# Finer split of the third gate/up weight chunk in the first FFN, two more load semaphores, and a reordered first-norm prologue on the Scalar and Vector engines

A Trainium2 kernel in raw Bass, reviewed for correctness before it was run.

## The reference

~~~python
import jax, jax.numpy as jnp
from jax import lax
import numpy as np
D_MODEL = 1024
BATCH = 1
SEQ = 256
DEPTH = 2
ATT_HEADS = 4
D_ATT = D_MODEL // 2
ATT_DV = D_ATT // ATT_HEADS
ATT_DK = ATT_DV // 2
CC_CH = D_MODEL // 4
CC_GROUPS = 4
CC_K = 31
SC_CH = D_MODEL // 4
SC_K = 3
D_MIX = D_ATT + CC_CH + SC_CH
Q_COLS = ATT_HEADS * 2 * ATT_DK
K_COLS = ATT_HEADS * 2 * ATT_DK
V_COLS = ATT_HEADS * ATT_DV
CC_COLS = 2 * CC_CH
SC_COLS = 3 * SC_CH
D_IN = Q_COLS + K_COLS + V_COLS + CC_COLS + SC_COLS
D_FF = ((8 * D_MODEL // 3 + 255) // 256) * 256
MEM_LEN = 256
XA_HEADS = 4
XA_HD = D_MODEL // XA_HEADS
Q_BLOCK = 128
EPS = 1e-6
kernel_name = "hymba_style_diffattn_conformer_shortconv_hybrid"
def rms_norm(x, g):
    xf = x.astype(jnp.float32)
    y = xf * lax.rsqrt(jnp.mean(xf * xf, axis=-1, keepdims=True) + EPS)
    return (y * g.astype(jnp.float32)).astype(x.dtype)
def layer_norm(x, g, b):
    xf = x.astype(jnp.float32)
    mu = jnp.mean(xf, axis=-1, keepdims=True)
    var = jnp.mean(jnp.square(xf - mu), axis=-1, keepdims=True)
    y = (xf - mu) * lax.rsqrt(var + EPS)
    return (y * g.astype(jnp.float32) + b.astype(jnp.float32)).astype(x.dtype)
def swiglu(h, w_gate, w_up, w_down):
    return (jax.nn.silu(h @ w_gate) * (h @ w_up)) @ w_down
def causal_depthwise_conv(u, w):
    k_w, c = w.shape
    return lax.conv_general_dilated(
        u, w[:, None, :].astype(u.dtype), window_strides=(1,), padding=[(k_w - 1, 0)],
        dimension_numbers=("NWC", "WIO", "NWC"), feature_group_count=c)
def diff_attention(q, k, v, lam, slopes):
    b, t = q.shape[0], q.shape[1]
    n_blocks = t // Q_BLOCK
    kpos = jnp.arange(t)
    scale = ATT_DK ** -0.5
    def block(i):
        start = i * Q_BLOCK
        qb = lax.dynamic_slice_in_dim(q, start, Q_BLOCK, axis=1)
        s = jnp.einsum("bqhcd,bkhcd->bhcqk", qb, k).astype(jnp.float32) * scale
        dist = (start + jnp.arange(Q_BLOCK))[:, None] - kpos[None, :]
        bias = -slopes[:, None, None] * dist.astype(jnp.float32)[None]
        s = jnp.where((dist >= 0)[None, None, None], s + bias[None, :, None], -jnp.inf)
        p = jax.nn.softmax(s, axis=-1)
        a = p[:, :, 0] - lam * p[:, :, 1]
        return jnp.einsum("bhqk,bkhd->bqhd", a.astype(v.dtype), v)
    out = lax.map(block, jnp.arange(n_blocks))
    return jnp.moveaxis(out, 0, 1).reshape(b, t, ATT_HEADS, ATT_DV)
def setup_inputs(seed: int = 0) -> dict:
    key = jax.random.key(seed)
    ks = iter(jax.random.split(key, 40))
    def nrm(shape, scale):
        return jax.random.normal(next(ks), shape, jnp.float32) * scale
    def gain(shape):
        return 1.0 + nrm(shape, 0.02)
    L, D, F = DEPTH, D_MODEL, D_FF
    return {
        "x": nrm((BATCH, SEQ, D), 1.0),
        "mem": nrm((BATCH, MEM_LEN, D), 1.0),
        "ffn1_norm": gain((L, D)),
        "ffn1_w_gate": nrm((L, D, F), D ** -0.5),
        "ffn1_w_up": nrm((L, D, F), D ** -0.5),
        "ffn1_w_down": nrm((L, F, D), F ** -0.5),
        "mix_norm": gain((L, D)),
        "w_in": nrm((L, D, D_IN), D ** -0.5),
        "lam_q1": nrm((L, ATT_DK), 0.1),
        "lam_k1": nrm((L, ATT_DK), 0.1),
        "lam_q2": nrm((L, ATT_DK), 0.1),
        "lam_k2": nrm((L, ATT_DK), 0.1),
        "diff_subln": gain((L, ATT_DV)),
        "cc_dw": nrm((L, CC_K, CC_CH), CC_K ** -0.5),
        "cc_dw_b": nrm((L, CC_CH), 0.01),
        "cc_ln_g": gain((L, CC_CH)),
        "cc_ln_b": nrm((L, CC_CH), 0.01),
        "sc_dw": nrm((L, SC_K, SC_CH), SC_K ** -0.5),
        "w_out": nrm((L, D_MIX, D), D_MIX ** -0.5),
        "xa_norm": gain((L, D)),
        "mem_norm": gain((L, D)),
        "xa_wq": nrm((L, D, XA_HEADS * XA_HD), D ** -0.5),
        "xa_wkv": nrm((L, D, 2 * XA_HEADS * XA_HD), D ** -0.5),
        "xa_wo": nrm((L, XA_HEADS * XA_HD, D), D ** -0.5),
        "ffn2_norm": gain((L, D)),
        "ffn2_w_gate": nrm((L, D, F), D ** -0.5),
        "ffn2_w_up": nrm((L, D, F), D ** -0.5),
        "ffn2_w_down": nrm((L, F, D), F ** -0.5),
        "final_norm": gain((D,)),
    }
def reference(x, mem, ffn1_norm, ffn1_w_gate, ffn1_w_up, ffn1_w_down, mix_norm, w_in,
              lam_q1, lam_k1, lam_q2, lam_k2, diff_subln, cc_dw, cc_dw_b, cc_ln_g, cc_ln_b,
              sc_dw, w_out, xa_norm, mem_norm, xa_wq, xa_wkv, xa_wo, ffn2_norm, ffn2_w_gate,
              ffn2_w_up, ffn2_w_down, final_norm):
    b, t, _ = x.shape
    slopes = 2.0 ** (-8.0 * jnp.arange(1, ATT_HEADS + 1, dtype=jnp.float32) / ATT_HEADS)
    for l in range(DEPTH):
        x = x + 0.5 * swiglu(rms_norm(x, ffn1_norm[l]), ffn1_w_gate[l], ffn1_w_up[l], ffn1_w_down[l])
        z = rms_norm(x, mix_norm[l]) @ w_in[l]
        zq, zk, zv, zc, zs = jnp.split(
            z, np.cumsum([Q_COLS, K_COLS, V_COLS, CC_COLS])[:].tolist(), axis=-1)
        lam_init = 0.8 - 0.6 * float(np.exp(-0.3 * l))
        lam = (jnp.exp(jnp.sum(lam_q1[l].astype(jnp.float32) * lam_k1[l].astype(jnp.float32)))
               - jnp.exp(jnp.sum(lam_q2[l].astype(jnp.float32) * lam_k2[l].astype(jnp.float32)))
               + lam_init)
        q = zq.reshape(b, t, ATT_HEADS, 2, ATT_DK)
        k = zk.reshape(b, t, ATT_HEADS, 2, ATT_DK)
        v = zv.reshape(b, t, ATT_HEADS, ATT_DV)
        o_att = diff_attention(q, k, v, lam, slopes)
        o_att = (rms_norm(o_att, diff_subln[l]) * (1.0 - lam_init)).reshape(b, t, D_ATT)
        ca, cg = jnp.split(zc, 2, axis=-1)
        u = ca * jax.nn.sigmoid(cg)
        u = causal_depthwise_conv(u, cc_dw[l]) + cc_dw_b[l]
        o_cc = jax.nn.silu(layer_norm(u, cc_ln_g[l], cc_ln_b[l]))
        gb, gc, hs = jnp.split(zs, 3, axis=-1)
        o_sc = gb * causal_depthwise_conv(gc * hs, sc_dw[l])
        x = x + jnp.concatenate([o_att, o_cc, o_sc], axis=-1) @ w_out[l]
        hq = (rms_norm(x, xa_norm[l]) @ xa_wq[l]).reshape(b, t, XA_HEADS, XA_HD)
        kv = rms_norm(mem, mem_norm[l]) @ xa_wkv[l]
        mk, mv = jnp.split(kv.reshape(b, MEM_LEN, 2, XA_HEADS, XA_HD), 2, axis=2)
        mk, mv = mk[:, :, 0], mv[:, :, 0]
        s = jnp.einsum("bqhd,bmhd->bhqm", hq, mk).astype(jnp.float32) * (XA_HD ** -0.5)
        p = jax.nn.softmax(s, axis=-1).astype(mv.dtype)
        o = jnp.einsum("bhqm,bmhd->bqhd", p, mv).reshape(b, t, XA_HEADS * XA_HD)
        x = x + o @ xa_wo[l]
        x = x + 0.5 * swiglu(rms_norm(x, ffn2_norm[l]), ffn2_w_gate[l], ffn2_w_up[l], ffn2_w_down[l])
    return rms_norm(x, final_norm)
_drawn_inputs = setup_inputs
def setup_inputs(seed=0):
    import zlib
    import numpy as np
    out = dict(_drawn_inputs(seed))
    spreads = {}
    factors = {'ffn1_norm': 3.739,
     'lam_q1': 3.103,
     'lam_k2': 2.801,
     'diff_subln': 4.854,
     'cc_dw_b': 7.347,
     'cc_ln_g': 6.607,
     'cc_ln_b': 8.0,
     'xa_norm': 8.0,
     'mem_norm': 8.0,
     'ffn2_norm': 6.05,
     'final_norm': 2.745}
    for name, (base, spread) in spreads.items():
        noise = np.random.default_rng([zlib.crc32(name.encode()), seed]).standard_normal(out[name].shape)
        drawn = base * np.exp(spread * noise) if base else spread * noise
        out[name] = __import__('jax').numpy.asarray(drawn.astype(out[name].dtype))
    for name, factor in factors.items():
        out[name] = (out[name] * factor).astype(out[name].dtype)
    return out
~~~

## The kernel before

This version passed the check below.

Parts that the change does not touch are left out, as marked.

~~~python
from contextlib import ExitStack
import concourse.bass as bass
from concourse import mybir
F32 = mybir.dt.float32
F32R = mybir.dt.float32r
BF16 = mybir.dt.bfloat16
ALU = mybir.AluOpType
ACT = mybir.ActivationFunctionType
AX_X = mybir.AxisListType.X
P = 128
EPS = 1e-6
NORMS = ("ffn1_norm", "mix_norm", "xa_norm", "ffn2_norm", "mem_norm")
D, T, L, F = 1024, 256, 2, 2816
HEADS, DK, DV = 4, 64, 128
CC, KC, KS = 256, 31, 3
XH, XD = 4, 256
KD = D // P
TT = T // P
N = 512
CF = P
STEPS = F // CF
LAST = STEPS - 1
BLOCK = 2048
RING = 3 * BLOCK
LOADS = 12
SLOTS_H = 4
OUT_ORDER = (3, 2, 0, 1)
AHEAD = 0
PIECES = ((0, 4),)
FFN_BLOCKS = 3 * STEPS
MIDDLE = 11 + 8 + 4 + 4 + 4
NB = 2 * FFN_BLOCKS + MIDDLE
NIN, NKV, NOUT, NQ, NO = 13, 8, 4, 6, 4
def head_parts(q):
    return ((0, 1), (1, 2), (2, 4), (4, 6), (6, 8)) if q == 0 else ((0, 4), (4, 8))
def late_parts(l, f, c):
    return ((0, 4), (4, 8)) if (l, f) == (0, 0) and c in (2, 3) else ((0, 8),)
def layer_blocks(l):
    def ffn(f):
        stage = f"ffn{f + 1}"
        for ks in head_parts(4 * l + 3 * f):
            for c in range(2):
                yield (stage, ("gu", c) + ks), 256 * (ks[1] - ks[0])
        for c in range(2, STEPS):
            for ks in late_parts(l, f, c):
                yield (stage, ("gu", c) + ks), 256 * (ks[1] - ks[0])
            if c < STEPS - 2:
                yield (stage, ("down", c - 2)), D
        for c in range(STEPS - 4, STEPS - 2):
            yield (stage, ("down", c)), D
        yield (stage, ("last",)), 2 * D
    yield from ffn(0)
    for stage, n in (("in", NIN), ("kv", NKV), ("out", NOUT), ("q", NQ), ("o", NO)):
        for i in range(n):
            yield (stage, i), BLOCK // 2 if stage in ("in", "q") and i < 4 else BLOCK
    yield from ffn(1)
RING_BLOCKS = [((l,) + name, width) for l in range(L) for name, width in layer_blocks(l)]
INDEX = {name: i for i, (name, width) in enumerate(RING_BLOCKS)}
def ring_places():
    place, before, at = [], [], 0
    for i, (_, w) in enumerate(RING_BLOCKS):
        at = 0 if at + w > RING else at
        same = [j for j in range(i) if place[j] < at + w and at < place[j] + RING_BLOCKS[j][1]]
        place.append(at)
        before.append(max(same) + 1 if same else 0)
        at += w
    return place, before
PLACE, BEFORE = ring_places()
A_PAIR = (1, 0, 2, 3)
A_CC, A_SC, A_ATT = 0, 2, 4
C_GAIN = 0
C_SUB = C_GAIN + 8 * len(NORMS)
C_CCW = C_SUB + 1
C_CCB = C_CCW + 2 * KC
C_LNG = C_CCB + 2
C_LNB = C_LNG + 2
C_SCW = C_LNB + 2
C_LAM = C_SCW + 2 * KS
C_INIT = C_LAM + 4 * DK
C_REST = C_INIT + 1
NPAR = C_REST + 1
K_ID = 0
K_MEAN = K_ID + P
K_DIST = K_MEAN + P
NCONST = K_DIST + TT * T
MASKED = 1e38
class Signals:
    def __init__(self, sem, events):
        self.sem, self.order, self.n, self.next = sem, {e: i for i, e in enumerate(events)}, len(events), 0
        assert len(self.order) == self.n
    def one(self, event):
        assert self.order[event] == self.next % self.n, event
        self.next += 1
        return 1
    def at(self, layer, event):
        return layer * self.n + self.order[event] + 1
def hymba_kernel(nc, x_d, mem_d, memT_d, w_d, par_d, const_d, fin_d, out_d):
    ctx = ExitStack()
    with ctx:
        def sb(name, shape, dt=F32):
            return ctx.enter_context(nc.sbuf_tensor(name, shape, dt))
        def sem(name):
            return ctx.enter_context(nc.semaphore(name))
        def overlay(first, second):
            with nc.sbuf_tensor(*first) as early:
                pass
            return early, ctx.enter_context(nc.sbuf_tensor(*second))
# ... lines 108 to 141 left out
        tail = scratch[:, 0:2 * T].rearrange("p (b t) -> p b t", b=2)
        gu = scratch[:, 2 * T:4 * T].rearrange("p (b t) -> p b t", b=2)
        sg = scratch[:, 4 * T:5 * T]
        hT = scratch[:, 5 * T:6 * T]
# ... lines 146 to 184 left out
        GG = ctx.enter_context(nc.psum_tensor("G", [P, 4, N], F32))
        G = [GG[:, i, :] for i in range(4)]
        DB = [ctx.enter_context(nc.psum_tensor(f"D{i}", [P, N], F32)) for i in range(4)]
# ... lines 188 to 196 left out
        s_out = sem("out_stored")
        w_in = [sem(f"w_loaded{i}") for i in range(LOADS)]
        s_hi = sem("w_hi_ready")
        s_lo = sem("w_lo_ready")
# ... lines 201 to 212 left out
        s_alo = sem("a_lo_ready")
        s_ssq = sem("ssq_ready")
        s_first = sem("first_tile_squares_ready")
        s_rinv = sem("rinv_ready")
# ... lines 217 to 241 left out
        att_pe = signals("att_pe", ["qT0", "qT1", "kT0", "kT1", "S0", "S1"] + [
            f"{e}{u + d}" for u in units for e, d in (("pv", -1), ("aT", 0), ("S", 2))
            if 0 <= u + d < len(units) and f"{e}{u + d}" != "pv7"] + ["pv7", "oT0", "oT1"])
        att_act = signals("att_act", ["q", "qT", "k", "kT", "v", "elam", "exp0"] + [
            e for u in units for e in
# ... lines 247 to 256 left out
        SCALE = DK ** -0.5
        XSCALE = XD ** -0.5
        SLOPES = [2.0 ** (-8.0 * (h + 1) / HEADS) for h in range(HEADS)]
        def part(i):
            return slice(PLACE[i], PLACE[i] + RING_BLOCKS[i][1])
        def heads(l, stage):
            return [i for i, ((bl, bs, n), _) in enumerate(RING_BLOCKS)
                    if (bl, bs) == (l, stage) and (n in (0, 1, 2, 3) if stage in ("in", "q") else n[0] == "gu" and n[1] < 2)]
        def after_ffn(l, f):
            return heads(l, "in") if f == 0 else heads(l + 1, "ffn1") if l + 1 < L else []
        def last_of(l, stage):
            n = {"ffn1": ("last",), "ffn2": ("last",), "out": NOUT - 1, "o": NO - 1}[stage]
            return INDEX[l, stage, n]
        LAST_STAGES = ("ffn1", "out", "o", "ffn2")
        FACTORS = (0.5, 1.0, 1.0, 0.5)
        ENDS = ((0, 0, N), (0, N, D), (1, 0, N), (1, N, D))
        def gu_end(l, f, c):
            ks = head_parts(4 * l + 3 * f)[-1] if c < 2 else late_parts(l, f, c)[-1]
            return INDEX[l, f"ffn{f + 1}", ("gu", c) + ks] + 1
        def chunk(l, f, c):
            return 2 * STEPS * l + STEPS * f + c + 1
# ... lines 278 to 291 left out
        STORED = ((0, 0, N), (0, N, D), (1, 0, 3 * P), (1, 3 * P, D))
# ... lines 293 to 299 left out
        XA_S = (DB[0], DB[1], G[2], G[3])
        XA_PT = (DB[2], DB[3], G[0], G[1])
        XA_O = G
        block = ctx.enter_context(nc.Block())
        @block.sync
        def _(sp):
            def source(i):
                (l, stage, n), w = RING_BLOCKS[i]
                if stage[:3] != "ffn":
                    at = l * NB + FFN_BLOCKS + {"in": 0, "kv": 11, "out": 19, "q": 23, "o": 27}[stage]
                    at, start = (at + n, 0) if stage not in ("in", "q") else (
                        (at + n // 2, n % 2 * w) if n < 4 else (at + n - 2, 0))
                    return w_d[at:at + 1].rearrange("a p n -> p a n")[:, :, start:start + w]
                base = l * NB + (0 if stage == "ffn1" else FFN_BLOCKS + MIDDLE)
                if n[0] == "gu":
                    at, (k0, k1) = base + (3 * n[1] - 1 if n[1] else 0) + n[2] // 4, n[2:]
                    if k1 - k0 == 8:
# ... lines 317 to 324 left out
            def load(i):
# ... lines 326 to 328 left out
                n = src.shape[1]
                sp.dma_start(w_raw[:, part(i)].rearrange("p (a n) -> p a n", a=n), src).then_inc(w_in[i % LOADS], 16)
            def load_par(l):
                if l:
# ... lines 333 to 337 left out
            for i, ((l, stage, n), _) in enumerate(RING_BLOCKS):
# ... lines 339 to 341 left out
                if i == 9:
                    sp.dma_start(const[:, K_MEAN:K_DIST], const_d[:, K_MEAN:K_DIST]).then_inc(s_mean, 16)
                if (l, stage, n) == (0, "ffn1", ("down", 0)):
                    load_par(0)
                if (stage, n) == ("ffn1", ("down", 4)):
                    sp.dma_start(m_raw[:, :, :], memT_d).then_inc(s_mraw, 16)
                if (l, stage, n) == (0, "ffn1", ("down", 5)):
                    sp.dma_start(vx[:, :, :], mem_d.rearrange("(t p) n -> p t n", p=P)).then_inc(s_mem, 16)
                if (stage, n) == ("ffn2", ("down", 4)) and l + 1 < L:
                    load_par(l + 1)
            sp.dma_start(fing, fin_d).then_inc(s_fing, 16)
# ... lines 353 to 358 left out
        def _(pool):
# ... lines 360 to 375 left out
            def norm(l, phase):
                pool.wait_ge(s_ssq, l * 4 + phase + 1)
                if (l, phase) == (0, 0):
                    pool.wait_ge(s_first, 2)
# ... lines 380 to 389 left out
                norm(l, 1)
                for t in range(TT):
                    squares = (att_act, att_dve)[t]
                    pool.wait_ge(squares.sem, squares.at(l, f"sso{t}"))
                    nc.gpsimd.tensor_tensor(varo[:, t, :], sso[:, t, :], over_dv[:, 0:HEADS], ALU.mult)
                    pool.drain()
                    rsqrt(ro[:, t, :], varo[:, t, :], varo[:, t, :], HEADS
                          ).then_inc(att_pool.sem, att_pool.one(f"ro{t}"))
                norm(l, 2)
                norm(l, 3)
        @block.scalar
        def _(act):
            A = nc.scalar.activation
            def split_block(i):
                if BEFORE[i]:
                    act.wait_ge(s_blk, BEFORE[i])
                act.wait_ge(w_in[i % LOADS], 16 * (i // LOADS + 1))
                A(w_hi[:, part(i)], w_raw[:, part(i)], ACT.Copy).then_inc(s_hi, 1)
            def split(l, stage, n):
                split_block(INDEX[l, stage, n] if stage[:3] == "ffn" else INDEX[l, stage, 0] + n)
            def a_hi_part(q, ks):
                for k in ks:
                    act.wait_ge(s_xT, 8 * q + k + 1)
                    if q == 0 and k >= 4:
                        act.wait_ge(s_alo, k - 3)
                    elif k >= 6:
                        act.wait_ge(s_alo, 8 * q + k - 1)
                    A(a_hi[:, k, :], xT(k, q), ACT.Copy, scale=gain(NORMS[q % 4], k)).then_inc(s_ahi, 1)
            def squares(q, n):
                for t in range(TT):
                    act.drain()
                    act.wait_ge(s_xup, 4 * (q - 1) + 2 * n + t + 1)
                    last = A(junk[:, 0:N], x[:, t, n * N:(n + 1) * N], ACT.Square, scale=D ** -0.5,
                             accum_out=ssq[:, n, t:t + 1])
                if n == 1:
                    last.then_inc(s_ssq, 1)
            def norm_start(q):
                squares(q, 0)
                a_hi_part(q, range(4))
                squares(q, 1)
                a_hi_part(q, range(4, 8))
            def first_norm():
                parts = head_parts(0)
                def part_of(p, c):
                    split(0, "ffn1", ("gu", c) + parts[p])
                def second_tile_squares(n):
                    act.drain()
                    for p in ((0, 1, 2), (3, 4))[n]:
                        act.wait_ge(s_x[p], 16)
                    return A(junk[:, 0:N], x[:, 1, n * N:(n + 1) * N], ACT.Square, scale=D ** -0.5,
                             accum_out=ssq[:, n, 1:2])
                a_hi_part(0, range(*parts[0]))
                part_of(0, 1)
                for p in (1, 2):
                    a_hi_part(0, range(*parts[p]))
                    part_of(p, 0)
                    part_of(p, 1)
                second_tile_squares(0)
                part_of(3, 0)
                a_hi_part(0, range(*parts[3]))
                part_of(3, 1)
                part_of(4, 0)
                a_hi_part(0, range(*parts[4]))
                second_tile_squares(1).then_inc(s_ssq, 1)
                part_of(4, 1)
                split(0, "ffn1", ("gu", 2, 0, 4))
                copy_tail(0, 0, 0)
                split(0, "ffn1", ("gu", 2, 4, 8))
                broadcast(0, 0)
                split(0, "ffn1", ("down", 0))
                silu(0, 0, 0)
                split(0, "ffn1", ("gu", 3, 0, 4))
                hidden_hi(0, 0, 0)
            def copy_tail(l, f, c):
                act.wait_ge(s_blk, gu_end(l, f, c))
                A(tail[:, :, :], GG[:, 2 * (c % 2):2 * (c % 2) + 2, T:], ACT.Copy).then_inc(s_tail, 1)
            def silu(l, f, c):
                act.wait_ge(s_gu, chunk(l, f, c))
                A(sg[:, :], gu[:, 0, :], ACT.Silu).then_inc(s_silu, 1)
            def hidden_hi(l, f, c):
                act.wait_ge(s_h, chunk(l, f, c))
                A(hT_hi[:, c % SLOTS_H, :], hT[:, :], ACT.Copy).then_inc(s_hhi, 1)
            def broadcast(l, f):
                act.wait_ge(s_bc, 2 * l + f + 1)
                A(rinv_bc[:, :], DB[0][:, 0:T], ACT.Copy, scale=float(CC)).then_inc(s_rbc, 1)
            def memory_hi(l, k):
                act.wait_ge(s_mraw, 16 * l + 16)
                A(m_hi[:, k, :], m_raw[:, k, :], ACT.Copy, scale=gain("mem_norm", k)).then_inc(s_mhi, 1)
            def memory_squares(t):
                act.drain()
                act.wait_ge(s_mem, 16)
                last = A(junk[:, :], vx[:, t, :], ACT.Square, scale=D ** -0.5, accum_out=ssm[:, t:t + 1])
                if t == TT - 1:
                    last.then_inc(s_ssm, 1)
            def ffn(l, f):
                stage = f"ffn{f + 1}"
                if (l, f) == (0, 0):
                    first_norm()
                else:
                    norm_start(4 * l + 3 * f)
                    split(l, stage, ("gu", 2, 0, 8))
                    split(l, stage, ("down", 0))
                    copy_tail(l, f, 0)
                    broadcast(l, f)
                    silu(l, f, 0)
                    hidden_hi(l, f, 0)
                for c in range(1, STEPS):
                    copy_tail(l, f, c)
                    if c + 2 < STEPS:
                        split(l, stage, ("gu", c + 2) + late_parts(l, f, c + 2)[-1])
                    if c == STEPS - 2:
                        split(l, stage, ("last",))
                    nexts = after_ffn(l, f) if c == LAST else []
                    for i in nexts[0:1]:
                        split_block(i)
                    silu(l, f, c)
                    if c < STEPS - 4:
                        split(l, stage, ("down", c))
                    if c == STEPS - 3:
                        split(l, stage, ("down", c - 1))
                    hidden_hi(l, f, c)
                    if c == STEPS - 3:
                        split(l, stage, ("down", c))
                    for i in nexts[1:]:
                        split_block(i)
                    if f == 0 and 7 <= c < 15:
                        memory_hi(l, c - 7)
                    if (l, f) == (0, 0) and 15 <= c < 17:
                        memory_squares(c - 15)
            def mixer(l):
# ... lines 520 to 578 left out
                def exp(u):
                    W = P * (u // HEADS + 1)
# ... lines 581 to 718 left out
                if p == 2:
                    scaled(1)
            scaled(2)
            act.wait_ge(s_fin[2], 1)
            t, lo, hi = STORED[2]
            act.dma_start(out_d[tok(t), lo:hi], y[:, t, lo:hi]).then_inc(s_out, 16)
        @block.vector
        def _(dve):
            V = nc.vector
            def split_block(i):
                dve.wait_ge(s_hi, i)
                V.tensor_tensor(w_lo[:, part(i)], w_raw[:, part(i)], w_hi[:, part(i)].bitcast(F32), ALU.subtract
                                ).then_inc(s_lo, 1)
            def split(l, stage, n):
                split_block(INDEX[l, stage, n] if stage[:3] == "ffn" else INDEX[l, stage, 0] + n)
            def a_lo_part(q, ks):
                for k in ks:
                    dve.wait_ge(s_ahi, 8 * q + k + 1)
                    V.scalar_tensor_tensor(a_lo[:, k, :], xT(k, q), gain(NORMS[q % 4], k),
                                           a_hi[:, k, :].bitcast(F32), ALU.mult, ALU.subtract).then_inc(s_alo, 1)
            def x_update(n, factor):
                for t in range(TT):
                    xs = x[:, t, n * N:(n + 1) * N]
                    V.scalar_tensor_tensor(xs, DB[2 * n + t][:, :], factor, xs, ALU.mult, ALU.add
                                           ).then_inc(s_xup, 1)
            def first_half(q):
                dve.wait_ge(s_half, q + 1)
                x_update(0, FACTORS[q % 4])
            def second_half(q):
                dve.wait_ge(s_blk, last_of(q // 4, LAST_STAGES[q % 4]) + 1)
                x_update(1, FACTORS[q % 4])
            def norm_lo(q):
                a_lo_part(q, range(0, 2))
                second_half(q - 1)
                a_lo_part(q, range(2, 8))
            def first_norm():
                dve.wait_ge(w_in[0], 16)
                V.tensor_copy(w_hi[:, part(0)], w_raw[:, part(0)])
                dve.drain()
                V.tensor_tensor(w_lo[:, part(0)], w_raw[:, part(0)], w_hi[:, part(0)].bitcast(F32), ALU.subtract
                                ).then_inc(s_lo, 1)
                dve.wait_ge(s_gain, 16)
                parts = head_parts(0)
                def part_of(p, c):
                    split(0, "ffn1", ("gu", c) + parts[p])
                def first_tile_squares(n):
                    for p in ((0, 1, 2), (3, 4))[n]:
                        dve.wait_ge(s_x[p], 16)
                    xs = x[:, 0, n * N:(n + 1) * N]
                    V.scalar_tensor_tensor(on_sb[:, n, :, :].rearrange("p h d -> p (h d)"), xs, 1.0 / D, xs, ALU.mult, ALU.mult,
                                           accum_out=ssq[:, n, 0:1]).then_inc(s_first, 1)
                a_lo_part(0, range(*parts[0]))
                part_of(0, 1)
                for p in (1, 2):
                    a_lo_part(0, range(*parts[p]))
                    part_of(p, 0)
                    part_of(p, 1)
                first_tile_squares(0)
                part_of(3, 0)
                a_lo_part(0, range(*parts[3]))
                part_of(3, 1)
                part_of(4, 0)
                a_lo_part(0, range(*parts[4]))
                first_tile_squares(1)
                part_of(4, 1)
                split(0, "ffn1", ("gu", 2, 0, 4))
                dve.wait_ge(s_mean, 16)
                V.tensor_copy(mean_r[:, :], mean_w)
                dve.wait_ge(s_id, 1)
                rinv_diag(0, 0)
                pair_sum(0, 0, 0)
                split(0, "ffn1", ("gu", 2, 4, 8))
                pair_scale(0, 0, 0)
                split(0, "ffn1", ("down", 0))
                hidden(0, 0, 0)
                split(0, "ffn1", ("gu", 3, 0, 4))
                hidden_lo(0, 0, 0)
            def rinv_diag(l, f):
                dve.wait_ge(s_rinv, 4 * l + 3 * f + 1)
                for t in range(TT):
                    V.tensor_scalar(diag_hi[:, tok(t)], ident, rinv[:, t:t + 1], None, ALU.mult)
                dve.drain()
                for t in range(TT):
                    last = V.scalar_tensor_tensor(diag_lo[:, tok(t)], ident, rinv[:, t:t + 1], diag_hi[:, tok(t)].bitcast(F32),
                                                  ALU.mult, ALU.subtract)
                last.then_inc(s_diag, 1)
            def pair_sum(l, f, c):
                dve.wait_ge(s_tail, chunk(l, f, c))
                V.tensor_tensor(gu[:, :, :], GG[:, 2 * (c % 2):2 * (c % 2) + 2, 0:T], tail[:, :, :], ALU.add
                                ).then_inc(s_sum, 1)
            def pair_scale(l, f, c):
                if c == 0:
                    dve.wait_ge(s_rbc, 2 * l + f + 1)
                dve.drain()
                V.tensor_tensor(gu[:, :, :], gu[:, :, :],
                                rinv_bc[:, :].rearrange("p (b t) -> p b t", b=1).to_broadcast([P, 2, T]), ALU.mult
                                ).then_inc(s_gu, 1)
            def hidden(l, f, c):
                dve.wait_ge(s_silu, chunk(l, f, c))
                V.tensor_tensor(hT[:, :], gu[:, 1, :], sg[:, :], ALU.mult).then_inc(s_h, 1)
            def hidden_lo(l, f, c):
                dve.wait_ge(s_hhi, chunk(l, f, c))
                V.tensor_tensor(hT_lo[:, c % SLOTS_H, :], hT[:, :], hT_hi[:, c % SLOTS_H, :].bitcast(F32),
                                ALU.subtract).then_inc(s_hlo, 1)
            def memory_lo(l, k):
                dve.wait_ge(s_mhi, KD * l + k + 1)
                V.scalar_tensor_tensor(m_lo[:, k, :], m_raw[:, k, :], gain("mem_norm", k),
                                       m_hi[:, k, :].bitcast(F32), ALU.mult, ALU.subtract).then_inc(s_mlo, 1)
            def ffn(l, f):
                stage = f"ffn{f + 1}"
                if (l, f) == (0, 0):
                    first_norm()
                else:
                    norm_lo(4 * l + 3 * f)
                    rinv_diag(l, f)
                    split(l, stage, ("gu", 2, 0, 8))
                    split(l, stage, ("down", 0))
                    pair_sum(l, f, 0)
                    pair_scale(l, f, 0)
                    hidden(l, f, 0)
                    hidden_lo(l, f, 0)
                for c in range(1, STEPS):
                    pair_sum(l, f, c)
                    pair_scale(l, f, c)
                    if c + 2 < STEPS:
                        split(l, stage, ("gu", c + 2) + late_parts(l, f, c + 2)[-1])
                    if c == STEPS - 2:
                        split(l, stage, ("last",))
                    nexts = after_ffn(l, f) if c == LAST else []
                    hidden(l, f, c)
                    if c < STEPS - 4:
                        split(l, stage, ("down", c))
# ... lines 851 to 855 left out
                    for i in nexts[0:3]:
                        split_block(i)
                    if f == 0 and 7 <= c < 15:
                        memory_lo(l, c - 7)
                if after_ffn(l, f):
                    first_half(4 * l + 3 * f)
                    split_block(after_ffn(l, f)[3])
            def mixer(l):
# ... lines 864 to 947 left out
                def scores(u):
                    t, h = u // HEADS, u % HEADS
                    W = P * (t + 1)
# ... lines 951 to 964 left out
                def combine(u):
                    W = P * (u // HEADS + 1)
# ... lines 967 to 1166 left out
        def _(pe):
            M = nc.tensor.matmul
            TR = nc.tensor.transpose
# ... lines 1170 to 1176 left out
            def wide(l, stage, i, ahi, alo, banks, ks, cols=N, ready=None, between=None):
                whi, wlo = weights(INDEX[l, stage, i])
                for n, k in enumerate(ks):
                    if n == 2 and between is not None:
                        between()
                    if ready is not None:
                        pe.wait_ge(s_alo, ready + k + 1)
                    for t in range(TT):
# ... lines 1185 to 1188 left out
            def tall(l, stage, i, hi, lo, banks, ks, ready=None, between=None):
                whi, wlo = weights(INDEX[l, stage, i])
                for n, k in enumerate(ks):
                    if n == len(ks) // 2 and between is not None:
                        between()
                    if ready is not None:
                        pe.wait_ge(s_alo, ready + k + 1)
                    for d in range(4):
                        out = banks[d // 2][:, d % 2 * T:(d % 2 + 1) * T]
                        w = slice(n * N + d * P, n * N + (d + 1) * P)
                        M(out, whi[:, w], hi[:, k, :], start=k == 0 and d % 2 == 0, stop=False)
                        M(out, whi[:, w], lo[:, k, :], start=False, stop=False)
                        last = M(out, wlo[:, w], hi[:, k, :], start=False, stop=k == KD - 1 and d % 2 == 1)
                last.then_inc(s_blk, 1)
            def first_down(l, stage, i, hi, lo, ks, between):
# ... lines 1204 to 1213 left out
            def down(l, stage, i, hi, lo, ks, start, between=None):
                whi, wlo = weights(INDEX[l, stage, i])
                for n, k in enumerate(ks):
                    if n == 1 and between is not None:
                        between()
                    for c in range(2):
                        w = slice(n * D + c * N, n * D + (c + 1) * N)
                        for t in range(TT):
                            last = product(DB[2 * c + t][:, :], hi[:, k, tok(t)], lo[:, k, tok(t)], whi[:, w],
                                           wlo[:, w], start and n == 0, False)
                last.then_inc(s_blk, 1)
            def last_down(q, hi, lo, ks):
# ... lines 1226 to 1238 left out
            def x_transposes(q, ks):
                if q == 0:
                    pe.wait_ge(s_x[[p[0] for p in head_parts(0)].index(ks[0])], 16)
                for k in ks:
                    for t in range(TT):
                        last = TR(xT(k, q)[:, tok(t)], x[:, t, k * P:(k + 1) * P], ident)
                    if k < 4 or q == 0:
                        last.then_inc(s_xT, 1)
                if ks[-1] == 7 and q:
                    last.then_inc(s_xT, 4)
            def second_transposes(q):
# ... lines 1250 to 1252 left out
                for i in range(4):
                    if i == 1:
                        second_transposes(q)
                    form(l, stage, i, a_hi, a_lo, G[0:2], range(2 * i, 2 * i + 2), ready=8 * q)
            def gate_up(l, f, c, ks, ready=None):
                for (bl, stage, n), _ in RING_BLOCKS:
                    if (bl, stage) == (l, f"ffn{f + 1}") and n[0:2] == ("gu", c) and n[2] <= ks[0] < n[3]:
                        k0, k1 = n[2:4]
                        whi, wlo = weights(INDEX[bl, stage, n])
                banks = G[2 * (c % 2):2 * (c % 2) + 2]
                for k in ks:
                    if ready is not None:
                        pe.wait_ge(s_alo, ready + k + 1)
                    both = a[:, k, :, :].rearrange("p a t -> p (a t)")
                    for b in range(2):
                        at = (2 * (k - k0) + b) * P
                        M(banks[b], whi[:, at:at + P], both, start=k == 0, stop=False)
                for k in ks:
                    for b in range(2):
                        at = (2 * (k - k0) + b) * P
                        last = M(banks[b][:, T:], wlo[:, at:at + P], a[:, k, 0, :], start=False, stop=k == KD - 1)
                if ks[-1] == k1 - 1:
                    last.then_inc(s_blk, 1)
            def transpose_pairs(src, banks, signals_, names):
                for b, bank in enumerate(banks):
                    for i in range(2):
                        for t in range(TT):
                            last = TR(bank[:, i * T + t * P:i * T + (t + 1) * P], src(t, 2 * b + i), ident)
                    if names[b]:
                        last.then_inc(signals_.sem, signals_.one(names[b]))
            def warm(n, cols=T):
                for _ in range(n):
                    M(DB[3][:, 0:cols], acc[:, 0, 0:P], acc[:, 1, 0:cols], start=True, stop=True)
            def ffn(l, f):
                stage, q = f"ffn{f + 1}", 4 * l + 3 * f
                parts = head_parts(0) if q == 0 else [(k, k + 2) for k in range(0, KD, 2)]
                if q == 0:
                    x_transposes(q, range(*parts[1]))
                    warm(1, P)
                for p, ks in enumerate(parts):
                    if p == 1 and q:
                        second_transposes(q)
                    if (q, p) == (0, 3):
                        x_transposes(q, range(*parts[4]))
                    gate_up(l, f, 0, range(*ks), ready=8 * q)
                    if q == 0 and p in (0, 2):
                        x_transposes(q, range(*parts[{0: 2, 2: 3}[p]]))
                    gate_up(l, f, 1, range(*ks))
                def rinv_broadcast():
                    pe.wait_ge(s_diag, 2 * l + f + 1)
                    M(DB[0][:, 0:T], mean_r[:, :], diag_hi, start=True, stop=False)
                    M(DB[0][:, 0:T], mean_r[:, :], diag_lo, start=False, stop=True).then_inc(s_bc, 1)
                if q:
                    rinv_broadcast()
                def hidden_ready(c):
                    pe.wait_ge(s_hlo, chunk(l, f, c))
                def down_chunk(c):
                    hidden_ready(c)
                    down(l, stage, ("down", c), hT_hi, hT_lo, (c % SLOTS_H,), c == 0)
                for c in range(2, STEPS):
                    pe.wait_ge(s_sum, chunk(l, f, c - 2))
                    for ks in ((0, 2), (2, 4), (4, 8)) if (q, c) == (0, 2) else late_parts(l, f, c):
                        gate_up(l, f, c, range(*ks))
                        if (q, c, ks) == (0, 2, (0, 2)):
                            rinv_broadcast()
                    if c < STEPS - 2:
                        down_chunk(c - 2)
                down_chunk(STEPS - 4)
                down_chunk(STEPS - 3)
                hidden_ready(LAST)
                ks = ((STEPS - 2) % SLOTS_H, LAST % SLOTS_H)
                if q < 4 * L - 1:
                    last_down(q, hT_hi, hT_lo, ks)
                    return
                whi, wlo = weights(last_of(l, stage))
                for t, at, end in ENDS:
                    c = at // N
                    for n, k in enumerate(ks):
                        w = slice(n * D + at, n * D + end)
                        last = product(DB[2 * c + t][:, at - c * N:end - c * N], hT_hi[:, k, tok(t)], hT_lo[:, k, tok(t)],
                                       whi[:, w], wlo[:, w], False, n == 1)
                    last.then_inc(s_piece, 1)
            def mixer(l):
                first_blocks(l, "in", 4 * l + 1, wide)
                wide(l, "in", 4, a_hi, a_lo, G[2:4], range(4))
                pe.wait_ge(conv_dve.sem, conv_dve.at(l, "u"))
                transpose_pairs(lambda t, i: u_sb[:, t, i * P:(i + 1) * P], [DB[0]], conv_pe, ["uT"])
                if l == 0:
                    pe.wait_ge(s_mdiag, 1)
                    for t in range(TT):
                        last = M(DB[3][:, tok(t)], mean_w, std[:, tok(t)], start=True, stop=True)
                    last.then_inc(s_mbc, 1)
                wide(l, "in", 5, a_hi, a_lo, G[2:4], range(4, 8))
                wide(l, "in", 6, a_hi, a_lo, G[0:2], range(8), cols=CC)
                pe.wait_ge(conv_act.sem, conv_act.at(l, "gbc"))
                wide(l, "in", 7, a_hi, a_lo, G[2:4], range(4))
                pe.wait_ge(conv_dve.sem, conv_dve.at(l, "gch"))
                transpose_pairs(lambda t, i: gch[:, t, i * P:(i + 1) * P], [DB[1]], conv_pe, ["sT"])
                transpose_pairs(lambda t, i: gbc[:, t, i * P:(i + 1) * P], [DB[2]], conv_pe, ["gbT"])
                wide(l, "in", 8, a_hi, a_lo, G[2:4], range(4, 8))
                wide(l, "in", 9, a_hi, a_lo, G[0:2], range(4))
                pe.wait_ge(att_act.sem, att_act.at(l, "q"))
                if l == 0:
                    pe.wait_ge(s_mrbc, 1)
                transpose_pairs(lambda t, i: zqk[:, 0, t, i * P:(i + 1) * P], [DB[3], DB[0]], att_pe, ["qT0", "qT1"])
                wide(l, "in", 10, a_hi, a_lo, G[0:2], range(4, 8))
                wide(l, "in", 11, a_hi, a_lo, G[2:4], range(4))
                pe.wait_ge(conv_act.sem, conv_act.at(l, "gbT"))
                pe.wait_ge(att_act.sem, att_act.at(l, "k"))
                transpose_pairs(lambda t, i: zqk[:, 1, t, i * P:(i + 1) * P], [DB[1], DB[2]], att_pe, ["kT0", "kT1"])
                wide(l, "in", 12, a_hi, a_lo, G[2:4], range(4, 8))
                def S(u):
                    t, h = u // HEADS, u % HEADS
                    W = P * (t + 1)
                    if u:
                        pe.wait_ge(att_dve.sem, att_dve.at(l, f"max{u - 1}"))
                    products = ((qk_hi, qk_hi), (qk_hi, qk_lo), (qk_lo, qk_hi))
                    for n, (q, k) in enumerate(products):
                        for c in range(2):
                            r = slice(c * DK, (c + 1) * DK)
                            last = M(DB[c][:, 0:W], q[r, h, tok(t)], k[r, HEADS + h, 0:W], start=n == 0, stop=n == 2)
                    last.then_inc(att_pe.sem, att_pe.one(f"S{u}"))
                def aT(u):
# ... lines 1376 to 1399 left out
                BETWEEN = {0: lambda: S(1), 4: lambda: moment("mean", A_ATT, DB[2]),
# ... lines 1401 to 1498 left out
def kernel(**inputs):
# ... lines 1500 to 1516 left out
    for l in range(L):
        def ffn(n):
            gate, up, down = (a[f"ffn{n}_w_{k}"][l] for k in ("gate", "up", "down"))
            for c in range(STEPS + 1):
                s = slice(c * CF, (c + 1) * CF)
                both = np.concatenate([gate[:, s], up[:, s]], 1)
                if c == 0 and n == 1:
                    for k, end in PIECES:
                        put(both[k * P:end * P])
# ... lines 1526 to 1579 left out
    args = [nc.dram_tensor(k, v.shape, F32, kind="ExternalInput").ap() for k, v in arrays.items()]
    out = nc.dram_tensor("out_dram", (T, D), F32, kind="ExternalOutput").ap()
# ... lines 1582 to 1585 left out
~~~

## The change

The change shortens the start of the first FFN. The first four k-tiles of gate/up chunk 2 become two ring blocks, so TensorE can begin that chunk once a 512-column block is split instead of a 1024-column one. Because thirteen blocks now fit in the first pass of the weight ring, the number of load semaphores rises to 14. The second-half squares, the `mean_r` copy and the first `pair_sum` move earlier, so that the reciprocal norm and PSUM bank release come sooner.

~~~diff
--- before.py
+++ after.py
@@ -21,9 +21,9 @@
 STEPS = F // CF
 LAST = STEPS - 1
 BLOCK = 2048
 RING = 3 * BLOCK
-LOADS = 12
+LOADS = 14
 SLOTS_H = 4
 OUT_ORDER = (3, 2, 0, 1)
 AHEAD = 0
 PIECES = ((0, 4),)
@@ -33,9 +33,11 @@
 NIN, NKV, NOUT, NQ, NO = 13, 8, 4, 6, 4
 def head_parts(q):
     return ((0, 1), (1, 2), (2, 4), (4, 6), (6, 8)) if q == 0 else ((0, 4), (4, 8))
 def late_parts(l, f, c):
-    return ((0, 4), (4, 8)) if (l, f) == (0, 0) and c in (2, 3) else ((0, 8),)
+    if (l, f) != (0, 0) or c not in (2, 3):
+        return ((0, 8),)
+    return ((0, 2), (2, 4), (4, 8)) if c == 2 else ((0, 4), (4, 8))
 def layer_blocks(l):
     def ffn(f):
         stage = f"ffn{f + 1}"
         for ks in head_parts(4 * l + 3 * f):
@@ -447,13 +449,14 @@
                 second_tile_squares(0)
                 part_of(3, 0)
                 a_hi_part(0, range(*parts[3]))
                 part_of(3, 1)
+                second_tile_squares(1).then_inc(s_ssq, 1)
                 part_of(4, 0)
                 a_hi_part(0, range(*parts[4]))
-                second_tile_squares(1).then_inc(s_ssq, 1)
                 part_of(4, 1)
-                split(0, "ffn1", ("gu", 2, 0, 4))
+                split(0, "ffn1", ("gu", 2, 0, 2))
+                split(0, "ffn1", ("gu", 2, 2, 4))
                 copy_tail(0, 0, 0)
                 split(0, "ffn1", ("gu", 2, 4, 8))
                 broadcast(0, 0)
                 split(0, "ffn1", ("down", 0))
@@ -776,18 +779,19 @@
                 first_tile_squares(0)
                 part_of(3, 0)
                 a_lo_part(0, range(*parts[3]))
                 part_of(3, 1)
+                first_tile_squares(1)
                 part_of(4, 0)
                 a_lo_part(0, range(*parts[4]))
-                first_tile_squares(1)
-                part_of(4, 1)
-                split(0, "ffn1", ("gu", 2, 0, 4))
                 dve.wait_ge(s_mean, 16)
                 V.tensor_copy(mean_r[:, :], mean_w)
+                part_of(4, 1)
+                split(0, "ffn1", ("gu", 2, 0, 2))
+                split(0, "ffn1", ("gu", 2, 2, 4))
+                pair_sum(0, 0, 0)
                 dve.wait_ge(s_id, 1)
                 rinv_diag(0, 0)
-                pair_sum(0, 0, 0)
                 split(0, "ffn1", ("gu", 2, 4, 8))
                 pair_scale(0, 0, 0)
                 split(0, "ffn1", ("down", 0))
                 hidden(0, 0, 0)
@@ -1310,9 +1314,9 @@
                     hidden_ready(c)
                     down(l, stage, ("down", c), hT_hi, hT_lo, (c % SLOTS_H,), c == 0)
                 for c in range(2, STEPS):
                     pe.wait_ge(s_sum, chunk(l, f, c - 2))
-                    for ks in ((0, 2), (2, 4), (4, 8)) if (q, c) == (0, 2) else late_parts(l, f, c):
+                    for ks in late_parts(l, f, c):
                         gate_up(l, f, c, range(*ks))
                         if (q, c, ks) == (0, 2, (0, 2)):
                             rinv_broadcast()
                     if c < STEPS - 2:
~~~

## The check

The check is the build for the chip, then a run in the instruction-level simulator with its race detector on. The run must end, and the outputs must be finite and agree with the reference within bounds. The ways it can end:

A. it passes
B. a data race: two accesses to the same memory (SBUF, PSUM or DRAM) that nothing orders, a PSUM bank conflict among them
C. a semaphore race: a wait that different increments can meet, or an increment or clear that is not ordered with a wait and can change what the wait sees
D. deadlock or hang: instructions wait on each other for ever, whether the build finds the cycle, the simulator stops, or the run times out
E. NaN or inf turns up in an output or on the way
F. wrong values: finite, but they differ from the reference by more than the check allows
G. a read of memory that was never written or still holds another tile's data, or an access out of bounds
H. the build refuses the kernel: no space, an operand or instruction that the hardware rules do not allow, or a check of the builder such as low-precision accumulation
I. the chip stops the program with an error

## The review, before the run

**Block order.** Layer 0 `ffn1` now yields head blocks 0–9, `gu 2` as 10 (0,2), 11 (2,4) and 12 (4,8), `down 0` as 13, `gu 3` as 14 and 15, and `down 1` as 16. `s_hi`, `s_lo` and `s_blk` are plain counts, so all three engines must follow this order.
- ScalarE runs 1–9, 10, 11, `copy_tail`, 12, `broadcast`, 13, `silu`, 14. Its loop at c=1 continues with 15 through `late_parts(...)[-1]`, then 16.
- VectorE takes block 0 itself, then 1–9, 10, 11, `pair_sum`, `rinv_diag`, 12, 13, 14. Its `dve.wait_ge(s_hi, i)` matches ScalarE's count.
- TensorE iterates `late_parts`, which for c=2 equals the old hard-coded tuple. `if ks[-1] == k1 - 1` now fires for each of the three parts, giving three increments for three blocks. Chunk 3 keeps two.

**Ring space.** The heads take 4·256 + 6·512 = 4096 columns, and 512 + 512 + 1024 brings the total to 6144, exactly RING. `down 0` wraps to 0 as before, so every other placement is unchanged. `BEFORE` is recomputed:
- Block 13 overlaps 0–3 and gets 4.
- Block 14 gets 6, block 15 gets 8 and block 16 gets 10.
- Block 17 covers 10–12 and gets 13.

**Load semaphores.** Blocks 0–12 load with no predecessor in the ring. With 12 semaphores, block 12 would share `w_in[0]` with block 0 while both could be in flight. With 14, the first sharing is block 14 with block 0. Load 14 overwrites blocks 4 and 5, and its ring wait should require `s_lo` ≥ 6, so block 0's wait has passed. Later values of i − `BEFORE[i]` are smaller than 14. The wait `16 * (i // LOADS + 1)` follows the same constant.

**Earlier `pair_sum(0, 0, 0)`.** It waits on `s_tail`. ScalarE's `copy_tail` needs `s_blk` ≥ `gu_end` = 9, reached after TensorE's last part of chunk 0. Neither depends on `rinv_diag`.
- TensorE waits `s_sum`, runs (0,2), then waits `s_diag`. VectorE reaches `rinv_diag` after `pair_sum`, and GpSimd's norm needs only `s_ssq` and `s_first`. There is no cycle.
- Banks: `pair_sum` reads G[0:2] after ScalarE has left them. TensorE may be writing G[2:4] at that time, and rewrites G[0:2] only after `s_sum`.
- `gu` cannot share memory with the diagonals, because the old order wrote the diagonals and then `gu` before TensorE had read them. `pair_scale` still drains before it reads `gu`.

**Earlier squares.** `second_tile_squares(1)` and `first_tile_squares(1)` wait on `s_x[3]` and `s_x[4]`. Neither `first_norm` issues a load, and the early weight loads have no ring wait, so these arrivals do not depend on the engines now waiting. `junk` is reused on one engine behind `act.drain()`. VectorE's two halves use different `on_sb` slices and `ssq` columns. The counts remain `s_ssq` 1 and `s_first` 2.

**`mean_r`.** The copy still follows `s_mean`, whose DMA is issued at i == 9. It still precedes `rinv_diag`, whose drain and `s_diag` cover TensorE's read.

**DB[0].** `rinv_broadcast` writes it after the (6,8) gate/up parts waited for `s_alo` = 8, so all reads of the transposes are finished.

**Numerics.** The k order, `start=k == 0` and the operands are unchanged, and `rinv_broadcast` stays after (0,2). It targets another bank, so the open chunk-2 group keeps its written bits.

**Least trusted place.** The partial gate/up branch of `source` is not shown. The address `n[2] // 4` with a column offset inside a 1024-wide block already serves (2,4), (4,6) and (6,8) for chunks 0 and 1, so (0,2) at offset 0 should work. A hidden condition keyed on the old name `("gu", 2, 0, 4)` would also break, but no visible line has one left. Two extra semaphores look small against the 256 on the core, of which some are reserved.

Chances: A 87%, B 3%, C 2%, D 3%, E 0.5%, F 2%, G 1%, H 1%, I 0.5%.

Forecast: A

## The result

The version passed the check. It also gave the right result on a Trainium2 chip.

## An earlier try

An earlier version of this change failed with a semaphore race:

~~~text
SemaphoreRace: SP (I-69) increments semaphore 114:w_loaded0 from 16 to 32 and is not ordered after DVE (I-2600)'s wait for it >= 16, which can be met by SP (I-52) (incremented it to 16) and also by this update: on hardware the wait may pass after either.
~~~

From that version to this one:

~~~diff
--- before.py
+++ after.py
@@ -16,19 +16,19 @@
 XH, XD = 4, 256
 KD = D // P
 TT = T // P
 N = 512
 CF = P
 STEPS = F // CF
 LAST = STEPS - 1
 BLOCK = 2048
 RING = 3 * BLOCK
-LOADS = 12
+LOADS = 14
 SLOTS_H = 4
 OUT_ORDER = (3, 2, 0, 1)
 AHEAD = 0
 PIECES = ((0, 4),)
 FFN_BLOCKS = 3 * STEPS
 MIDDLE = 11 + 8 + 4 + 4 + 4
 NB = 2 * FFN_BLOCKS + MIDDLE
 NIN, NKV, NOUT, NQ, NO = 13, 8, 4, 6, 4
 def head_parts(q):
~~~

## Which parts matter

Each of these was run through the same check:

- the change without its part at lines 25 to 25 (from `LOADS = 12`) of the kernel before: failed with a semaphore race ("SemaphoreRace: SP (I-69) increments semaphore 114:w_loaded0 from 16 to 32 and is not ordered after DVE (I-2600)'s wait for it >= 16, which can be met by SP (I-52) (incremented it to 16) and also by this update: on hardware the wait may pass after either.")

## Why

**Load semaphores decide it.** `load` signals `w_in[i % LOADS]`, and a consumer waits for `16 * (i // LOADS + 1)`. Under this check, the second of two loads that share a semaphore must not be able to meet the first one's wait; here it is ordered after that wait. What holds a load back is the ring: a load that reuses columns must wait for the blocks that held them, as counted by `BEFORE`. The wait itself is in lines left out.

Before the change, the ring's first pass held ten head blocks and two blocks of chunk 2. That makes twelve blocks over 4096 + 2048 = 6144 columns, exactly `RING`. Block 12, the first to reuse `w_in[0]`, was `("down", 0)`. It wrapped onto blocks 0 to 3, so `BEFORE[12]` was 4 and its load came after block 0 had been consumed.

Cutting `("gu", 2, 0, 4)` in two puts thirteen blocks into the same columns. Block 12 is now `("gu", 2, 4, 8)`. It has fresh columns and `BEFORE[12]` is 0, so the ring does not hold its load back. With `LOADS = 12` it would signal `w_in[0]` while VectorE's `dve.wait_ge(w_in[0], 16)` for block 0 might still be pending.

Both the earlier try and the run without the `LOADS` line failed exactly there. The tool names `w_loaded0` going from 16 to 32, unordered after a VectorE wait for 16. The Trainium skill's page "DMA: Bandwidth & Descriptors" gives the physical reason. Engines of a DMA finish independently, so early completions of a second DMA can fill the count that a wait for the first expects.

With `LOADS = 14`, the first sharing is block 14 with block 0. `BEFORE[14]` is 6, so its load follows the splitting of blocks 0 to 5. By the same count 13 would also do: block 13 shares with block 0 and has `BEFORE` 4. That value was not run.

**Counted blocks.** `s_hi`, `s_lo` and `s_blk` count blocks, so all engines must agree on the finer cut. Both split streams name `("gu", 2, 0, 2)` and then `("gu", 2, 2, 4)`. TensorE takes its parts from `late_parts`, and `if ks[-1] == k1 - 1` fires once per part. Had one split stream kept the old name, the `INDEX` lookup would have found no such key (not run).

**The earlier `pair_sum(0, 0, 0)`.** In VectorE's order it now comes after the splits of blocks 10 and 11 and before `rinv_diag`. It waits for `s_tail`. ScalarE's `copy_tail` waits for `s_blk` of 9, which TensorE reaches after block 8. VectorE has already issued everything TensorE needs for that, including `a_lo_part(0, range(*parts[4]))`. TensorE's wait for `s_diag` comes only after its wait for `s_sum`, so no circle forms. Placing `pair_sum` before that last `a_lo_part` would have closed one: block 8 needs `s_alo` of 8, which VectorE would not yet have produced (not run).

**The earlier squares and `mean_r`.** The squares still wait for `s_x[3]` and `s_x[4]`, write the same `ssq` columns and signal the same number of times. `mean_r` is still written after `s_mean` and before `rinv_diag`, whose `s_diag` releases TensorE's read.

**What is not settled.** Only the `LOADS` line was removed by itself. The reorderings are shown safe together by the pass, and separately only by reading.

## On a chip

This version also gave the right result on a Trainium2 chip, so the pass and the chip agree here. One right result on a chip does not exclude an ordering fault that depends on DMA timing, such as the shared load semaphore; this rests on the Trainium skill's page "DMA: Bandwidth & Descriptors", which reports stale reads with two DMAs in flight on one semaphore. No chip run of the version with twelve semaphores is shown.

## The review in hindsight

The forecast was right. The deciding step was: "With 12 semaphores, block 12 would share `w_in[0]` with block 0 while both could be in flight." It came from counting the ring's first pass in real widths and recomputing `BEFORE`. It names the same semaphore as the tool message of the earlier try, and its pair of blocks fits that message's increments to 16 and to 32. The review then checked the first sharing under the new value, block 14 with block 0, which is the check that separates the passing version from the failing one.

One step was stated more than shown: "Later values of i − `BEFORE[i]` are smaller than 14." The review lists no `BEFORE` beyond block 17. The code supports the claim: after the first prologue no block is narrower than 1024 columns, and counting through `ring_places`, early wraps included, gives at most 7 for every block after 14. That count would have closed it.

The review placed its least trust in the hidden branch of `source`. That was fair given what is left out, and the pass closes it.

## What to carry to other kernels

When a change cuts a transfer into smaller pieces, recount how many loads can be outstanding before the buffer first forces a wait, and compare that with the number of semaphores in rotation. Here the total of 6144 columns stayed the same, yet the thirteenth load made twelve semaphores too few. For each load, find the previous user of its semaphore and name the wait that puts the new load after that user's wait.
